# RG-LRU gate products split into 64×64 array tiles, with matching ScalarE gate reads

A Trainium2 kernel in raw Bass, reviewed for correctness before it was run.

## The reference

~~~python
import jax, jax.numpy as jnp
from jax import lax
import numpy as np
D_MODEL = 1024
BATCH = 1
SEQ = 256
DEPTH = 1
HEAD_DIM = 64
N_Q_HEADS = 8
N_KV_HEADS = 2
Q_GROUP = N_Q_HEADS // N_KV_HEADS
Q_WIDTH = N_Q_HEADS * HEAD_DIM
KV_WIDTH = N_KV_HEADS * HEAD_DIM
AXIS_DIM = HEAD_DIM // 2
ROPE_THETA = 10000.0
Q_BLOCK = 128
GRID_W = 64
LRU_WIDTH = D_MODEL
LRU_BLOCKS = 16
LRU_BLOCK_W = LRU_WIDTH // LRU_BLOCKS
CONV_WIDTH = 4
CONV_PAD = (1, 2)
RG_C = 8.0
N_BRANCHES = 2
IN_WIDTH = Q_WIDTH + 2 * KV_WIDTH + 2 * LRU_WIDTH + N_BRANCHES * D_MODEL
SPLITS = (Q_WIDTH, Q_WIDTH + KV_WIDTH, Q_WIDTH + 2 * KV_WIDTH,
          Q_WIDTH + 2 * KV_WIDTH + LRU_WIDTH, Q_WIDTH + 2 * KV_WIDTH + 2 * LRU_WIDTH)
N_EXPERTS = 32
TOP_K = 4
D_FF = D_MODEL
SWIGLU_LIMIT = 7.0
SWIGLU_ALPHA = 1.702
DISPATCH_BLOCK = 256
NORM_EPS = 1e-6
kernel_name = 'hybrid_gqa_rglru_moe_encoder'
def rmsnorm(x, g):
    xf = x.astype(jnp.float32)
    y = xf * lax.rsqrt(jnp.mean(xf * xf, axis=-1, keepdims=True) + NORM_EPS)
    return (y * g.astype(jnp.float32)).astype(x.dtype)
def axial_rope_tables(S, dtype):
    rows = S // GRID_W
    row = jnp.repeat(jnp.arange(rows, dtype=jnp.int32), GRID_W).astype(jnp.float32)
    col = jnp.tile(jnp.arange(GRID_W, dtype=jnp.int32), rows).astype(jnp.float32)
    inv = ROPE_THETA ** (-jnp.arange(0, AXIS_DIM, 2, dtype=jnp.float32) / AXIS_DIM)
    ang_r = row[:, None] * inv[None, :]
    ang_c = col[:, None] * inv[None, :]
    f = lambda a: a[None, :, None, :].astype(dtype)
    return f(jnp.cos(ang_r)), f(jnp.sin(ang_r)), f(jnp.cos(ang_c)), f(jnp.sin(ang_c))
def rotate(x, cos, sin):
    x1, x2 = jnp.split(x, 2, axis=-1)
    return jnp.concatenate([x1 * cos - x2 * sin, x2 * cos + x1 * sin], axis=-1)
def apply_axial_rope(x, tables):
    cos_r, sin_r, cos_c, sin_c = tables
    return jnp.concatenate([rotate(x[..., :AXIS_DIM], cos_r, sin_r),
                            rotate(x[..., AXIS_DIM:], cos_c, sin_c)], axis=-1)
def block_attention(q, k, v):
    B, S = q.shape[0], q.shape[1]
    scale = HEAD_DIM ** -0.5
    qb = q.reshape(B, S // Q_BLOCK, Q_BLOCK, N_KV_HEADS, Q_GROUP, HEAD_DIM)
    qb = jnp.moveaxis(qb, 1, 0)
    def one_block(qblk):
        s = jnp.einsum('bqkgd,bskd->bkgqs', qblk, k).astype(jnp.float32) * scale
        p = jax.nn.softmax(s, axis=-1).astype(v.dtype)
        return jnp.einsum('bkgqs,bskd->bqkgd', p, v)
    o = lax.map(one_block, qb)
    return jnp.moveaxis(o, 0, 1).reshape(B, S, Q_WIDTH)
def depthwise_conv(x, w, b):
    C = x.shape[-1]
    y = lax.conv_general_dilated(x, w[:, None, :].astype(x.dtype), window_strides=(1,),
                                 padding=(CONV_PAD,), dimension_numbers=('NWC', 'WIO', 'NWC'),
                                 feature_group_count=C)
    return y + b
def block_diag(x, w, b):
    B, S, _ = x.shape
    xb = x.reshape(B, S, LRU_BLOCKS, LRU_BLOCK_W)
    y = jnp.einsum('bsnc,ncd->bsnd', xb, w) + b
    return y.reshape(B, S, LRU_WIDTH)
def linear_combine(earlier, later):
    a1, b1 = earlier
    a2, b2 = later
    return a1 * a2, a2 * b1 + b2
def rglru(x, wa, ba, wi, bi, lam, reverse):
    r = jax.nn.sigmoid(block_diag(x, wa, ba)).astype(jnp.float32)
    i = jax.nn.sigmoid(block_diag(x, wi, bi))
    log_a = RG_C * r * jax.nn.log_sigmoid(lam.astype(jnp.float32))
    a = jnp.exp(log_a)
    u = jnp.sqrt(-jnp.expm1(2.0 * log_a)) * (i * x).astype(jnp.float32)
    _, h = lax.associative_scan(linear_combine, (a, u), reverse=reverse, axis=1)
    return h.astype(x.dtype)
def token_mixer(h, w_in, b_in, q_norm_g, k_norm_g, conv_w, conv_b, lru_wa, lru_ba,
                lru_wi, lru_bi, lru_lambda, w_attn_o, w_lru_o, w_out):
    B, S, _ = h.shape
    proj = h @ w_in + b_in
    q, k, v, xr, yr, gate_logits = jnp.split(proj, SPLITS, axis=-1)
    tables = axial_rope_tables(S, h.dtype)
    q = apply_axial_rope(rmsnorm(q.reshape(B, S, N_Q_HEADS, HEAD_DIM), q_norm_g), tables)
    k = apply_axial_rope(rmsnorm(k.reshape(B, S, N_KV_HEADS, HEAD_DIM), k_norm_g), tables)
    v = v.reshape(B, S, N_KV_HEADS, HEAD_DIM)
    attn = block_attention(q, k, v)
    xc = depthwise_conv(xr, conv_w, conv_b)
    lru = (rglru(xc, lru_wa[0], lru_ba[0], lru_wi[0], lru_bi[0], lru_lambda[0], False)
           + rglru(xc, lru_wa[1], lru_ba[1], lru_wi[1], lru_bi[1], lru_lambda[1], True))
    rec = lru * jax.nn.gelu(yr, approximate=True)
    g_attn, g_rec = jnp.split(jax.nn.sigmoid(gate_logits), N_BRANCHES, axis=-1)
    merged = g_attn * (attn @ w_attn_o) + g_rec * (rec @ w_lru_o)
    return merged @ w_out
def moe_ffn(h, w_router, b_router, w_gu, b_gu, w_down, b_down):
    B, S, D = h.shape
    t = h.reshape(B * S, D)
    T = B * S
    A = T * TOP_K
    logits = (t @ w_router + b_router).astype(jnp.float32)
    top_val, top_idx = lax.top_k(logits, TOP_K)
    gates = jax.nn.softmax(top_val, axis=-1).astype(t.dtype)
    e_flat = top_idx.reshape(A).astype(jnp.int32)
    tok_flat = jnp.arange(A, dtype=jnp.int32) // TOP_K
    e_sorted, order = lax.sort((e_flat, jnp.arange(A, dtype=jnp.int32)), num_keys=2)
    tok_sorted = tok_flat[order]
    gate_sorted = gates.reshape(A)[order]
    counts = jnp.bincount(e_flat, length=N_EXPERTS)
    padded = (counts + DISPATCH_BLOCK - 1) // DISPATCH_BLOCK * DISPATCH_BLOCK
    start = jnp.cumsum(counts) - counts
    pend = jnp.cumsum(padded)
    pstart = pend - padded
    dest = pstart[e_sorted] + jnp.arange(A, dtype=jnp.int32) - start[e_sorted]
    n_blocks = (A + N_EXPERTS * (DISPATCH_BLOCK - 1) + DISPATCH_BLOCK - 1) // DISPATCH_BLOCK
    P = n_blocks * DISPATCH_BLOCK
    buf = jnp.zeros((P, D), t.dtype).at[dest].set(t[tok_sorted])
    blk_start = jnp.arange(n_blocks, dtype=jnp.int32) * DISPATCH_BLOCK
    blk_exp = jnp.minimum(jnp.searchsorted(pend, blk_start, side='right'), N_EXPERTS - 1)
    def expert_block(args):
        xb, e = args
        gu = xb @ w_gu[e] + b_gu[e]
        g, u = jnp.split(gu, 2, axis=-1)
        g = jnp.minimum(g, SWIGLU_LIMIT)
        u = jnp.clip(u, -SWIGLU_LIMIT, SWIGLU_LIMIT)
        act = g * jax.nn.sigmoid(SWIGLU_ALPHA * g) * (u + 1.0)
        return act @ w_down[e] + b_down[e]
    out_buf = lax.map(expert_block, (buf.reshape(n_blocks, DISPATCH_BLOCK, D), blk_exp))
    y_sorted = out_buf.reshape(P, D)[dest] * gate_sorted[:, None]
    y = jax.ops.segment_sum(y_sorted, tok_sorted, num_segments=T)
    return y.reshape(B, S, D)
def setup_inputs(seed: int = 0) -> dict:
    key = jax.random.key(seed)
    ks = jax.random.split(key, 24)
    f32 = jnp.float32
    nrm = lambda k, shape, fan_in: jax.random.normal(k, shape, f32) * (fan_in ** -0.5)
    small = lambda k, shape: 0.01 * jax.random.normal(k, shape, f32)
    gain = lambda k, shape: 1.0 + 0.05 * jax.random.normal(k, shape, f32)
    u = jax.random.uniform(ks[13], (DEPTH, 2, LRU_WIDTH), f32, 0.9, 0.999)
    s = u ** (1.0 / RG_C)
    lru_lambda = jnp.log(s) - jnp.log1p(-s)
    return {
        'x': jax.random.normal(ks[0], (BATCH, SEQ, D_MODEL), f32),
        'norm1_g': gain(ks[1], (DEPTH, D_MODEL)),
        'w_in': nrm(ks[2], (DEPTH, D_MODEL, IN_WIDTH), D_MODEL),
        'b_in': small(ks[3], (DEPTH, IN_WIDTH)),
        'q_norm_g': gain(ks[4], (DEPTH, HEAD_DIM)),
        'k_norm_g': gain(ks[5], (DEPTH, HEAD_DIM)),
        'conv_w': nrm(ks[6], (DEPTH, CONV_WIDTH, LRU_WIDTH), CONV_WIDTH),
        'conv_b': small(ks[7], (DEPTH, LRU_WIDTH)),
        'lru_wa': nrm(ks[8], (DEPTH, 2, LRU_BLOCKS, LRU_BLOCK_W, LRU_BLOCK_W), LRU_BLOCK_W),
        'lru_ba': small(ks[9], (DEPTH, 2, LRU_BLOCKS, LRU_BLOCK_W)),
        'lru_wi': nrm(ks[10], (DEPTH, 2, LRU_BLOCKS, LRU_BLOCK_W, LRU_BLOCK_W), LRU_BLOCK_W),
        'lru_bi': small(ks[11], (DEPTH, 2, LRU_BLOCKS, LRU_BLOCK_W)),
        'lru_lambda': lru_lambda,
        'w_attn_o': nrm(ks[14], (DEPTH, Q_WIDTH, D_MODEL), Q_WIDTH),
        'w_lru_o': nrm(ks[15], (DEPTH, LRU_WIDTH, D_MODEL), LRU_WIDTH),
        'w_out': nrm(ks[16], (DEPTH, D_MODEL, D_MODEL), D_MODEL),
        'norm2_g': gain(ks[17], (DEPTH, D_MODEL)),
        'w_router': nrm(ks[18], (DEPTH, D_MODEL, N_EXPERTS), D_MODEL),
        'b_router': small(ks[19], (DEPTH, N_EXPERTS)),
        'w_gu': nrm(ks[20], (DEPTH, N_EXPERTS, D_MODEL, 2 * D_FF), D_MODEL),
        'b_gu': small(ks[21], (DEPTH, N_EXPERTS, 2 * D_FF)),
        'w_down': nrm(ks[22], (DEPTH, N_EXPERTS, D_FF, D_MODEL), D_FF),
        'b_down': small(ks[23], (DEPTH, N_EXPERTS, D_MODEL)),
        'final_g': gain(ks[12], (D_MODEL,)),
    }
def reference(x, norm1_g, w_in, b_in, q_norm_g, k_norm_g, conv_w, conv_b, lru_wa, lru_ba,
              lru_wi, lru_bi, lru_lambda, w_attn_o, w_lru_o, w_out, norm2_g, w_router,
              b_router, w_gu, b_gu, w_down, b_down, final_g):
    for l in range(DEPTH):
        h = rmsnorm(x, norm1_g[l])
        x = x + token_mixer(h, w_in[l], b_in[l], q_norm_g[l], k_norm_g[l], conv_w[l], conv_b[l],
                            lru_wa[l], lru_ba[l], lru_wi[l], lru_bi[l], lru_lambda[l],
                            w_attn_o[l], w_lru_o[l], w_out[l])
        h = rmsnorm(x, norm2_g[l])
        x = x + moe_ffn(h, w_router[l], b_router[l], w_gu[l], b_gu[l], w_down[l], b_down[l])
    return rmsnorm(x, final_g)
_drawn_inputs = setup_inputs
def setup_inputs(seed=0):
    import zlib
    import numpy as np
    out = dict(_drawn_inputs(seed))
    spreads = {}
    factors = {'q_norm_g': 3.595,
     'k_norm_g': 3.316,
     'lru_ba': 22.193,
     'lru_bi': 13.862,
     'b_gu': 8.0,
     'b_down': 8.0}
    for name, (base, spread) in spreads.items():
        noise = np.random.default_rng([zlib.crc32(name.encode()), seed]).standard_normal(out[name].shape)
        drawn = base * np.exp(spread * noise) if base else spread * noise
        out[name] = __import__('jax').numpy.asarray(drawn.astype(out[name].dtype))
    for name, factor in factors.items():
        out[name] = (out[name] * factor).astype(out[name].dtype)
    return out
~~~

## The kernel before

This version passed the check below.

Parts that the change does not touch are left out, as marked.

~~~python
import numpy as np
import concourse.bass as bass
from concourse import mybir
from contextlib import ExitStack
P = 128
D = 1024
TOK = 256
T = TOK // P
KD = D // P
HD = 64
NQ, NKV = 8, 2
NH = NQ + NKV
QW, KVW = NQ * HD, NKV * HD
QKV = QW + 2 * KVW
GRID_W = 64
THETA = 10000.0
EPS = 1e-6
RG_C = 8.0
TAPS, PAD_L, PAD_R = 4, 1, 2
NE, TOPK = 32, 4
FF = 1024
LIMIT, ALPHA = 7.0, 1.702
BANK = 512
CH = 4096
SLOTS = 8
PAIRS = 3
PER = 6
UNROLL = 4
AHEAD = 2
CAP = 64
ROUNDS = TOK // CAP
FAR = 4096.0
WARM = 13
C_G1, C_G2, C_BIN, C_CW, C_CB, C_LB, C_LAM, C_COS, C_SIN, C_BGU, C_WR = (
    0, 8, 16, 48, 80, 88, 120, 136, 264, 392, 904)
C_ALL = C_WR + KD * NE
def encoder_layer(nc, x, consts, squares, rows, pre, w_lru, w_gu, w_down, b_down, out):
    f32, f32r, bf16, i32, u32 = (mybir.dt.float32, mybir.dt.float32r, mybir.dt.bfloat16, mybir.dt.int32,
                                 mybir.dt.uint32)
    ALU, ACT, AX = mybir.AluOpType, mybir.ActivationFunctionType, mybir.AxisListType
    ctx = ExitStack()
    with ctx:
        def sb(name, shape, dt=f32):
            return ctx.enter_context(nc.sbuf_tensor(name, shape, dt))
        def sem(name):
            return ctx.enter_context(nc.semaphore(name))
        twice = [(f"slots{i}", [P, 2 * CH]) for i in range(SLOTS // 2)] + [("lru", [P, 4 * 2048]), ("late", [P, CH]),
                                                                      ("qT", [P, NQ // 2, TOK])]
        with ExitStack() as rounded:
            *pair_r, lru_r, late_r, qT_r = (rounded.enter_context(nc.sbuf_tensor(n + "_r", s, f32r)) for n, s in twice)
# ... lines 51 to 53 left out
        LOWS = 2 * PAIRS
        kn = lambda b: b.rearrange("p (k n) -> p k n", n=TOK)
        hT = kn(ring[LOWS][:, 0:KD * TOK])
        hT_lo, hT_hi = kn(ring_r[LOWS][:, 0:KD * TOK]), kn(wide_r[:, 0:KD * TOK])
        lru_w_sb = ring[LOWS][:, KD * TOK:].rearrange("p (m c n) -> p m c n", m=4, c=4)
        xc = kn(wide[:, KD * TOK:])
        x_sb = sb("x_sb", [P, T, D])
        hn = sb("hn", [P, T, D])
        MARGIN = PAD_L + TOK + PAD_R
# ... lines 63 to 78 left out
        k_twice = pbuf[:, QKV + NH * HD:QKV + NH * HD + T * NKV * P]
        cst = sb("cst", [P, C_ALL])
        sq = sb("sq", [P, 4, P])
        brt = sb("brt", [P, NE])
        small = sb("small", [P, 256])
        ident, upper, ones, slotno = (sq[:, i, :] for i in range(4))
        hb = cst[:, C_BIN + 16:C_BIN + 32]
        gA = hn[:, :, :].rearrange("p t d -> p (t d)").rearrange("p (k n) -> p k n", k=KD)
        col = [0]
# ... lines 88 to 106 left out
        gu_sb, gub = lru[:, 0:1024], lru[:, 1024:2048]
        fin_g, sig = lru[:, 2048:3072], lru[:, 3072:3584]
        qT_flat = qT[:, :, :].rearrange("p a n -> p (a n)")
        xgT = [by_k(lru[:, 4096:4608]), by_k(qT_flat[:, 0:KD * CAP])]
        actT = [by_k(lru[:, 4608:5120]), by_k(lru[:, 3584:4096])]
        xg_sb = qT_flat[:, KD * CAP:2 * KD * CAP]
        pair_out = [lru[:, 5120:6144], lru[:, 6144:7168]]
        sel_next, sel_gate = by_t(lru[:, 7168:7296]), by_t(lru[:, 7296:7552])
        sgT = [by_t(lru[:, 7552:7808]), by_t(lru[:, 7808:8064])]
        NCOL = (ROUNDS + 1) * NE
        tflat = lru[:, 1024:2048]
        x_flat = x_sb[:, :, :].rearrange("p t d -> p (t d)")
        g2 = scratch(KD)
        rank_col = sb("rank_col", [P, T, NCOL])[:, :, :]
        gate = sb("gate", [P, T, NE])[:, :, :]
        logit = tflat[:, 0:64].rearrange("p (t e) -> p t e", t=T)
        top8 = tflat[:, 64:80].rearrange("p (t k) -> p t k", t=T)
        idx_f = tflat[:, 80:96].rearrange("p (t k) -> p t k", t=T)
        ex4 = tflat[:, 96:104].rearrange("p (t k) -> p t k", t=T)
        g4 = tflat[:, 104:112].rearrange("p (t k) -> p t k", t=T)
        nmax, esum, einv = tflat[:, 112:114], tflat[:, 114:116], tflat[:, 116:118]
        hot = tflat[:, 128:384].rearrange("p (t k e) -> p t k e", t=T, k=TOPK)
        hotg = tflat[:, 384:640].rearrange("p (t k e) -> p t k e", t=T, k=TOPK)
        mask = tflat[:, 640:704].rearrange("p (t e) -> p t e", t=T)
        mask_b = tflat[:, 835:867].bitcast(bf16).rearrange("p (t e) -> p t e", t=T)
        ranked = tflat[:, 768:832].rearrange("p (t e) -> p t e", t=T)
        cmax, rnd, rnd2 = tflat[0:1, 832:833], tflat[0:1, 833:834], tflat[0:1, 834:835]
        idx_u = sb("idx_u", [P, T, 8], u32)
        passes = sb("passes", [1, 2], i32)
        x2 = hn
        as_cols = lambda b: b.rearrange("p (q r) -> p q r", r=4)
        x2_cols = lambda t, h: x2[:, t, h * BANK:(h + 1) * BANK].rearrange("p (r q) -> p q r", r=4)
        bdn, gateT = pair_out[1][0:NE, :], sgT[1][0:NE, :, :]
        gv = gub.rearrange("p (j h n) -> p j h n", j=KD, h=2)
        as3 = lambda b: b.rearrange("p (j n) -> p j n", j=KD)
        ps = ctx.enter_context(nc.psum_tensor("ps", [P, 8, BANK], f32))
        def half(bank, h):
            return ps[:, bank, h * TOK:(h + 1) * TOK]
        cst_in, tables_in, sq_in, bias_in, late_in, out_done_dma = (
            sem(n) for n in ("cst_in", "tables_in", "sq_in", "bias_in", "late_in", "out_stored"))
        x_in = [sem(f"x_in{t}") for t in range(T)]
        ident_in, first_half = sem("ident_in"), sem("first_half_in")
        slot_full = [sem(f"slot_full{i}") for i in range(SLOTS)]
        extra_full = [sem(f"extra_full{i}") for i in range(2)]
        half_full = {k: sem(f"half_full{k}") for k in (41, 43, 40)}
        fin_in = sem("fin_g_in")
        router_in = sem("router_weights_in")
        lruw_in = sem("lru_weights_in")
        split_hi, split_lo = sem("chunk_high"), sem("chunk_low")
        h_hi, h_lo = sem("h_high"), sem("h_low")
        lru_free, rec_ok, rec_high, rec_low, attn_high, attn_low = (
            sem(n) for n in ("lru_scaled", "recurrent_ok", "recurrent_high", "recurrent_low", "attn_high", "attn_low"))
        chunk_used = [sem(f"chunk_used{j}") for j in range(PER)]
        gu_done, dn_done = chunk_used[3], chunk_used[5]
        v_step, a_step = sem("v_step"), sem("a_step")
        sq_sum, var_inv, rstd_ok, normed = sem("sq_sum"), sem("var_inv"), sem("rstd_ok"), sem("normed")
        tposed, hT_v = sem("tposed"), sem("hT_v")
        ones_ok, rstd_row, first_high = sem("ones_ok"), sem("rstd_row"), sem("first_h_high")
        group_done, group_read = sem("group_done"), sem("group_read")
        qkv_done, qkv_ok = sem("qkv_done"), sem("qkv_ok")
        conv_ok, conv_half = sem("conv_ok"), sem("conv_half")
        margins = sem("margins")
        gate_ps, gate_read, lru_x, lru_t, lru_w, lru_s, lru_unit = (
            sem(n) for n in ("lru_gate_ps", "lru_gate_read", "lru_exp", "lru_t", "lru_w", "lru_s", "lru_unit"))
        gelu_ok, xT_v, xT_a, wrg_ok, warm_ok = (
            sem(n) for n in ("gelu_ok", "x2T_v", "x2T_a", "router_weights_ok", "warm_ok"))
        tables_ok, scale_ok = sem("rope_tables_ok"), sem("q_scale_ok")
        lam_e, lam_ok, hb_ok = sem("lam_exp"), sem("lam_ok"), sem("half_bias_ok")
        qk_inv, qk_rs, rot_ok, qk_tp, qk_cp = sem("qk_inv"), sem("qk_rs"), sem("rot_ok"), sem("qk_tposed"), sem("qk_copied")
        score_ps, max_ok, exp_ok, prob_ok, pT_ps, pT_ok, pv_ps, attn_ok = (
            sem(n) for n in ("score_ps", "max_ok", "exp_ok", "prob_ok", "probT_ps", "probT_ok", "pv_ps", "attn_ok"))
        branch_ps, merged_ok, mixed_ps, x2_ok = sem("branch_ps"), sem("merged_ok"), sem("mixed"), sem("x2_ok")
        logit_ps, top_ok, ex_ok, mask_ok, rank_ps, gateT_ps, cols_ok, passes_ok, tri_ok = (
# ... lines 180 to 193 left out
        CHUNKS, UNIT = 8, CH // 2
        PLACE = [2 * (c % PAIRS) for c in range(CHUNKS)]
        UNITS = [(8, 0), (8, 1), (9, 0), (9, 1), (10, 0), (10, 1), (11, 0), (11, 1), (13, 0), (13, 1),
                 (12, 0), (12, 1), (14, 0), (14, 1)]
        UNIT_SLOT = [4, 5, 0, 1, 4, 5, 0, 1, LOWS, 4, 5, 0, 1, LOWS]
        UNIT_FREED = [(group_done, 16), (group_done, 16), (group_done, 20), (group_done, 20), (group_done, 26),
                      (group_done, 28), (group_done, 30), (group_done, 32), (gate_ps, 32), (branch_ps, 2),
                      (branch_ps, 3), (branch_ps, 4), (branch_ps, 6), (branch_ps, 7)]
        BR_UNIT, MIX_UNIT = 4, 10
        SLOT_ORDER = [2, 3, 4, 5, 0, 1, LOWS, SLOTS - 1]
        EARLIER = [PLACE.count(s) + UNIT_SLOT.count(s) for s in range(SLOTS - 1)] + [1]
        FREED = {2: (group_done, 24), 4: (branch_ps, KD), 5: (mixed_ps, 1), 0: (mixed_ps, 2), 1: (mixed_ps, 3),
                 LOWS: (mixed_ps, 4)}
        EXTRA = (3, 42)
        HALVES = {41: x_flat, 43: pbuf[:, 0:2048], 40: xr_flat[:, 0:2048]}
        GU_FIRST = [lru[:, 0:1024], lru[:, 5120:6144], lru[:, 2048:3072], lru[:, 3072:4096]]
        SP_UNROLL = 3 * UNROLL
        PE_UNROLL = 4 * UNROLL
        RING_CHUNKS = [k for k in range(PER * SP_UNROLL) if k not in EXTRA]
        SINGLES = len(RING_CHUNKS) - 2
# ... lines 214 to 219 left out
        CONSUMED = ([(group_done, 4), (group_done, 8), (qkv_done, T), (qkv_done, 2 * T)]
                    + [(group_done, 12)])
        IN_CHUNK, Q_CHUNK = [0, 1, 4, 5, 6, 7], 2
        CAST_V, UNIT_CAST_V = (5,), (2, 3)
        SCORES_AT, VALUES_FROM, VALUES_AT = (16, 19, 22, 25), (19, 22, 25, 28), (21, 23, 26, 29)
        def casts_before(c):
            return 2 * sum(b not in CAST_V for b in range(c))
        WIDTH = [KD * 2 * KVW if c == Q_CHUNK + 1 else CH for c in range(CHUNKS)]
# ... lines 228 to 253 left out
        LAST_SLOTS = [SLOT_ORDER[(j - 2 - len(EXTRA)) % SLOTS] for j in range(2)]
        LAST_AFTER = [(nj[0] + (1 if nj[1] < 4 else AHEAD), nj[1]) for nj in (divmod(j - SLOTS, PER) for j in range(2))]
# ... lines 256 to 261 left out
        def _(sp):
# ... lines 263 to 266 left out
            def expert_load(k):
# ... lines 268 to 277 left out
                else:
                    sp.dma_start(slot(s), expert_src(n if j < 4 else n - 1, j)).then_inc(slot_full[s], 16)
            def half_load(dst, k, r, full):
                n, j = step_of(k)
                sp.dma_start(dst, expert_src(n if j < 4 else n - 1, j)[:, r * 2048:(r + 1) * 2048]).then_inc(full, 16)
            def unit_load(u):
                sp.wait_ge(*UNIT_FREED[u])
                dst = kn(unit_whole(u)) if u < BR_UNIT else unit_whole(u)
                sp.dma_start(dst, unit_src(u)).then_inc(slot_full[UNIT_SLOT[u]], 16)
            for c in range(1, CHUNKS):
                if c >= PAIRS:
# ... lines 289 to 296 left out
                if c == 2:
                    sp.dma_start(cst[:, C_COS:C_WR], consts[:, C_COS:C_WR]).then_inc(tables_in, 16)
                    for h in range(2):
                        for b in range(2):
                            of, to = slice(64 * h, 64 * h + 64), slice(b, P, 2)
                            sp.dma_start(g2[to, 4 * h:4 * h + 4],
                                         consts[of, C_G2 + 4 * b:C_G2 + 4 * b + 4]).then_inc(router_in, 16)
                            w, o = 4 * NE, C_WR
                            sp.dma_start(cst[to, o + w * h:o + w * h + w],
                                         consts[of, o + w * b:o + w * b + w]).then_inc(router_in, 16)
                    sp.dma_start(ring[LOWS][:, KD * TOK:], w_lru[0]).then_inc(lruw_in, 16)
                if c == 6:
                    sp.wait_ge(gate_ps, 16)
                    sp.dma_start(ring[LOWS][:, KD * TOK:], w_lru[1]).then_inc(lruw_in, 16)
            for u in range(4):
# ... lines 312 to 371 left out
            for n in range(2 * T):
                t, cols = n // 2, slice((n % 2) * BANK, (n % 2 + 1) * BANK)
                sp.wait_ge(fin_ok, n + 1)
                sp.dma_start(out[t * P:(t + 1) * P, cols], x_sb[:, t, cols]).then_inc(out_done_dma, 16)
            sp.wait_ge(out_done_dma, 16 * 2 * T)
        @block.scalar
        def _(act):
            act.dma_start(ident, squares[:, 0, :]).then_inc(ident_in, 16)
            act.dma_start(cst[:, 0:C_COS], consts[:, 0:C_COS]).then_inc(cst_in, 16)
            def sum_squares(junk, src, t):
                nc.scalar.activation(junk[:, t, :], src[:, t, :], ACT.Square,
                                     accum_out=ssum[:, t:t + 1]).then_inc(sq_sum, 1)
            def root(turn, tiles):
# ... lines 385 to 392 left out
                w = WIDTH[c] // 2
                for i in parts:
                    if c == 0:
                        act.wait_ge(*((first_half, 16), landed(0))[i])
                    nc.scalar.activation(high(c)[:, i * w:(i + 1) * w], whole(c)[:, i * w:(i + 1) * w],
                                         ACT.Copy).then_inc(split_hi, 1)
            def unit_split_high(u):
                act.wait_ge(*unit_landed(u))
                nc.scalar.activation(unit_high(u), unit_whole(u), ACT.Copy).then_inc(split_hi, 1)
            def group(i):
                act.wait_ge(group_done, i + 1 if i < 4 else i // 2 * 2 + 2)
                src = half(4 + i, 0) if i < 4 else half(4 + (i // 2) % 2, i % 2)
                if i < 8:
                    if i == 0:
                        act.wait_ge(margins, 1)
                        act.wait_ge(hb_ok, 2)
                    nc.scalar.activation(xr[:, i, PAD_L:PAD_L + TOK], src, ACT.Identity,
                                         bias=cst[:, C_BIN + i:C_BIN + i + 1]).then_inc(group_read, 1)
                elif i < 16:
                    nc.scalar.activation(gelu[:, i - 8, :], src, ACT.Identity,
                                         bias=cst[:, C_BIN + i:C_BIN + i + 1]).then_inc(group_read, 1)
                else:
                    dst = gA[:, i - 16, :] if i < 24 else gR[:, i - 24, :]
                    if i == 24:
                        act.wait_ge(conv_ok, KD)
                    nc.scalar.activation(dst, src, ACT.Tanh, scale=0.5,
                                         bias=hb[:, i - 16:i - 15]).then_inc(group_read, 1)
            def lru_gates(u, blocks):
                if u == 1 and blocks[0] == 0:
                    act.wait_ge(lru_unit, 1)
                for c in blocks:
                    for m in range(4):
                        n = 16 * u + 4 * c + m
                        act.wait_ge(gate_ps, n // 2 * 2 + 2)
                        dst = (lruR if m % 2 == 0 else lruI)[:, (m // 2 * 4 + c) * TOK:(m // 2 * 4 + c + 1) * TOK]
                        b = C_LB + m * 8 + 4 * u + c
                        nc.scalar.activation(dst, half(6 + (n % 4) // 2, n % 2), ACT.Tanh, scale=0.5,
                                             bias=cst[:, b:b + 1]).then_inc(gate_read, 1)
            def lru_decay(u, part):
                blocks = [((4 * d + c) * TOK, 8 * d + 4 * u + c) for d in range(2) for c in range(4)]
                if part == 0:
                    act.wait_ge(gate_read, 16 * (u + 1))
                    act.wait_ge(lam_ok, 1)
                if part == 0:
                    for o, k in blocks:
                        nc.scalar.activation(lruA[:, o:o + TOK], lruR[:, o:o + TOK], ACT.Exp, scale=lam_h[:, k:k + 1],
                                             bias=lam_h[:, k:k + 1]).then_inc(lru_x, 1)
                elif part == 1:
                    act.wait_ge(lru_x, 9 * u + 8)
                    nc.scalar.activation(lruE, lruA, ACT.Square).then_inc(lru_x, 1)
                else:
                    act.wait_ge(lru_x, 9 * (u + 1))
                    for o, k in blocks:
                        nc.scalar.activation(lruR[:, o:o + TOK], lruR[:, o:o + TOK], ACT.Tanh, scale=lam_h[:, k:k + 1],
                                             bias=lam_h[:, k:k + 1]).then_inc(lru_t, 1)
            def lru_root(u):
                act.wait_ge(lru_w, u + 1)
                nc.scalar.activation(lruE, lruE, ACT.Sqrt, scale=-0.25).then_inc(lru_s, 1)
            def copy_qk():
                for j in range(2):
                    act.wait_ge(qk_tp, j + 1)
                    nc.scalar.activation(qT[:, 2 * j:2 * j + 2, :].rearrange("p a n -> p (a n)"), ps[:, j, :],
                                         ACT.Copy).then_inc(qk_cp, 1)
                act.wait_ge(qk_tp, 3)
                nc.scalar.activation(kT[:, :, :].rearrange("p a n -> p (a n)"), ps[:, 2, :], ACT.Copy).then_inc(qk_cp, 1)
            load_sqrt_table(1)
            for t in range(T):
                act.wait_ge(x_in[t], 16)
                sum_squares(hn, x_sb, t)
            root(1, slice(0, T))
            act.dma_start(sq[:, 1:, :], squares[:, 1:, :]).then_inc(sq_in, 16)
            split_high(0, [0])
            act.wait_ge(hT_v, 4)
            nc.scalar.activation(hT_hi[:, 0:4], hT[:, 0:4], ACT.Copy).then_inc(first_high, 1)
            split_high(0, [1])
            split_high(1)
            act.wait_ge(lam_e, 1)
            nc.scalar.activation(lam_t[1], lam_t[0], ACT.Exp, scale=-1.0).then_inc(lam_e, 1)
            for i in range(4):
                group(i)
# ... lines 473 to 497 left out
            def pair_exps(j):
# ... lines 499 to 501 left out
                for a in range(2):
                    for t in range(T):
                        b, h = a * T + t, t * NH + 2 * j + a
                        nc.scalar.activation(prob[:, a, t, :], ps[:, a, t * TOK:(t + 1) * TOK], ACT.Exp,
                                             bias=neg_max[:, b:b + 1], scale=q_scale[:, h:h + 1],
                                             accum_out=exp_sum[:, b:b + 1]).then_inc(exp_ok, 1)
            def pair_probs(j):
# ... lines 509 to 516 left out
            def recurrent_high(u):
                if u == 0:
                    act.wait_ge(lru_free, 2)
                act.wait_ge(rec_ok, u + 1)
                nc.scalar.activation(rec_hi[u], xc[:, 4 * u:4 * u + 4, :], ACT.Copy).then_inc(rec_high, 1)
            def attention_high():
                act.wait_ge(attn_ok, NQ // 2)
# ... lines 524 to 561 left out
            for t in range(T):
# ... lines 563 to 565 left out
                nc.scalar.activation(x2T[:, t, 4:8, :].rearrange("p k n -> p (k n)"), ps[:, 5, :],
                                     ACT.Copy).then_inc(xT_a, 1)
                root(2 + t, slice(t, t + 1))
            for t in range(T):
                act.wait_ge(top_ok, t + 1)
                nc.scalar.activation(ex4[:, t, :], top8[:, t, 0:TOPK], ACT.Exp, bias=nmax[:, t:t + 1],
                                     accum_out=esum[:, t:t + 1]).then_inc(ex_ok, 1)
            def at_least(sem_, value):
# ... lines 574 to 583 left out
            def step(n, i, first=False, last=False):
# ... lines 585 to 591 left out
                at_least(g_ok, n + 1)
                nc.scalar.activation(as3(sig), gv[:, :, 0, :], ACT.Sigmoid, scale=ALPHA).then_inc(sig_ok, 1)
                if not first:
                    down_copy(n - 1, (i - 1) % UNROLL)
# ... lines 596 to 615 left out
        def _(dve):
# ... lines 617 to 646 left out
            inverse_variance(ssum, T)
            def high_part(dst, whole):
                return nc.vector.tensor_copy(dst, whole)
            def low_part(dst, whole, hi):
                return nc.vector.tensor_tensor(dst, whole, hi.bitcast(f32), ALU.subtract)
            def split_high(c):
# ... lines 653 to 759 left out
            def lru_input(u):
                dve.wait_ge(gate_read, 16 * (u + 1))
                for d in range(2):
                    link(nc.vector.scalar_tensor_tensor(out=rows(lruI)[:, d], in0=rows(lruI)[:, d], scalar=1.0,
# ... lines 764 to 784 left out
            def recurrent_branch(u):
# ... lines 786 to 788 left out
                cs = slice(4 * u, 4 * u + 4)
                nc.vector.tensor_tensor(xc[:, cs, :], xc[:, cs, :], gelu[:, cs, :], ALU.mult).then_inc(rec_ok, 1)
            def recurrent_low(u):
                dve.wait_ge(rec_high, u + 1)
                cs = slice(4 * u, 4 * u + 4)
                low_part(rec_lo[:, cs, :], xc[:, cs, :], rec_hi[u]).then_inc(rec_low, 1)
            def attention_low():
                dve.wait_ge(attn_high, 1)
# ... lines 797 to 824 left out
            def pair_attn(j):
                dve.wait_ge(pv_ps, j + 1)
                nc.vector.tensor_copy(attnT[:, j, :], half(6 + j % 2, 0)).then_inc(attn_ok, 1)
            pair_max(0)
            split_low(7)
# ... lines 830 to 955 left out
            def column(n):
                return slice(n, n + 1) if isinstance(n, int) else bass.ds(dve.snap(n), 1)
            def select(n):
                dve.wait_ge(xg_ps, value(n))
# ... lines 960 to 962 left out
            def step(n, i, last=False):
# ... lines 964 to 980 left out
                if isinstance(n, int):
                    bias = cst[:, C_BGU + 16 * n:C_BGU + 16 * (n + 1)]
                else:
                    bias = cst[:, bass.ds(dve.snap((n & (NE - 1)) * 16) + C_BGU, 16)]
                tp0 = 6 if isinstance(n, int) and n == 0 else 4
                nc.vector.tensor_tensor(gub.rearrange("p (j n) -> p j n", j=16),
                                        ps[:, tp0:tp0 + 2, :].rearrange("p b (j n) -> p (b j) n", n=CAP),
                                        bias.unsqueeze(2).to_broadcast([P, 16, CAP]), ALU.add).then_inc(tp_read, 1)
                dve.wait_ge(tp_read, n1)
                nc.vector.tensor_scalar(gv[:, :, 0, :], gv[:, :, 0, :], LIMIT, None, ALU.min).then_inc(g_ok, 1)
# ... lines 991 to 1011 left out
            for t in range(T):
                inverse_variance(ssum[:, t:t + 1], 2 * T + t + 1)
                dve.wait_ge(rstd_ok, 4 + t)
                for h in range(2):
                    cols = slice(h * BANK, (h + 1) * BANK)
                    nc.vector.scalar_tensor_tensor(out=x_sb[:, t, cols], in0=ps[:, 2 * t + h, :], scalar=rstd[:, t:t + 1],
                                                   in1=fin_g[:, cols], op0=ALU.mult, op1=ALU.mult).then_inc(fin_ok, 1)
        @block.gpsimd
        def _(pool):
            pool.wait_ge(bias_in, 48)
            pool.wait_ge(tables_in, 16)
            halves = lambda b: b.rearrange("p t (a b i) -> p t a b i", a=2, b=2)
            cos_in, sin_in = (cst[:, o:o + T * HD].rearrange("p (t d) -> p t d", t=T) for o in (C_COS, C_SIN))
            for gain, cos, sin in ((gain_q, cos_q, sin_q), (gain_k, cos_k, sin_k)):
                nc.gpsimd.tensor_tensor(cos, cos_in, gain.unsqueeze(1).to_broadcast([P, T, HD]),
                                        ALU.mult).then_inc(tables_ok, 1)
                other = gain.rearrange("p (a b i) -> p a b i", a=2, b=2)
                for b in range(2):
                    nc.gpsimd.tensor_tensor(halves(sin)[:, :, :, b], halves(sin_in)[:, :, :, b],
                                            other[:, :, 1 - b].unsqueeze(1).to_broadcast([P, T, 2, HD // 4]),
                                            ALU.mult).then_inc(tables_ok, 1)
        @block.tensor
        def _(pe):
            def chunk_in(c):
                pe.wait_ge(split_lo, c + 1)
            def product(dst, sides, start=True, stop=True, ahead=()):
                for q, (a, b) in enumerate(((0, 0), (1, 0), (0, 1))):
                    for signal, value in (ahead[q] if ahead else ()):
                        pe.wait_ge(signal, value)
                    for k, (st, mv) in enumerate(sides):
                        ins = nc.tensor.matmul(dst, st[a], mv[b], start=start and q == 0 and k == 0,
                                               stop=stop and q == 2 and k == len(sides) - 1)
                return ins
# ... lines 1045 to 1048 left out
            def transposes(rows):
                for t in range(T):
                    pe.wait_ge(x_in[t], 16)
                    for k in range(KD):
                        o = (k % 2) * TOK + t * P
                        ins = nc.tensor.transpose(ps[:, k // 2, o:o + P], rows[:, t, k::KD], ident)
                        if t == T - 1:
                            ins.then_inc(tposed, 1)
            def rstd_rows():
                pe.wait_ge(ones_ok, 1)
                for t in range(T):
                    pe.wait_ge(normed, t + 1)
                    cols = slice(t * P, (t + 1) * P)
                    ins = nc.tensor.matmul(half(*rstd_ps)[:, cols], all_ones, diag[:, cols], start=True, stop=True)
                ins.then_inc(rstd_row, 1)
            def group(i):
# ... lines 1065 to 1068 left out
                        chunk_in(c)
                else:
                    u, per = (i - 24) // 2, 2
                    w = unit(u, KD)
                    if i % per == 0:
                        pe.wait_ge(*unit_low_ok(u))
                pe.wait_ge(group_read, i // 2 * 2 - 2)
                cols = slice((i % per) * P, (i % per + 1) * P)
                product(half(4 + (i // 2) % 2, i % 2),
                        [([b[:, k, cols] for b in w], (hT_hi[:, k, :], hT_lo[:, k, :])) for k in range(KD)]
                        ).then_inc(group_done, 1)
            def first_groups():
                w = chunk(0, KD)
                for q, (a, b, ks) in enumerate(((0, 0, range(4)), (0, 0, range(4, KD)), (0, 1, range(KD)), (1, 0, range(KD)))):
                    if q < 2:
                        pe.wait_ge(split_hi, q + 1)
                        pe.wait_ge(*((first_high, 1), (h_hi, 1))[q])
                    if q == 2:
                        pe.wait_ge(h_lo, 1)
                    if q == 3:
                        pe.wait_ge(split_lo, 1)
                    for i in range(4):
                        for k in ks:
                            ins = nc.tensor.matmul(half(4 + i, 0), w[a][:, k, i * P:(i + 1) * P],
                                                   (hT_hi, hT_lo)[b][:, k, :],
                                                   start=(q == 0 and k == 0), stop=(q == 3 and k == KD - 1))
                        if q == 3:
                            ins.then_inc(group_done, 1)
            def lru_gate_products(u, blocks):
                pe.wait_ge(lruw_in, 16 * (u + 1))
                for c in [4 * u + b for b in blocks]:
                    pe.wait_ge(conv_ok, c + 1)
                    for m in range(4):
                        n = 4 * c + m
                        if n >= 4:
                            pe.wait_ge(gate_read, n // 2 * 2 - 2)
                        nc.tensor.matmul(half(6 + (n % 4) // 2, n % 2), lru_w_sb[:, m, c % 4, :], xc[:, c, :],
                                         start=True, stop=True).then_inc(gate_ps, 1)
            pe.wait_ge(ident_in, 16)
            transposes(x_sb)
            rstd_rows()
            for _ in range(WARM):
                nc.tensor.transpose(ps[:, 7, 0:P], ident, ident)
            first_groups()
            for i in range(4, 8):
                group(i)
            for part in range(2):
                chunk_in(Q_CHUNK + part)
                w = chunk(Q_CHUNK + part, KD)
                n_col = QW if part == 0 else 2 * KVW
                for t in range(T):
                    toks = slice(t * P, (t + 1) * P)
                    product(ps[:, 2 * t + part, 0:n_col],
                            [((hT_hi[:, k, toks], hT_lo[:, k, toks]), [b[:, k, :] for b in w]) for k in range(KD)]
                            ).then_inc(qkv_done, 1)
            lru_gate_products(0, range(4))
            for i in range(8, 14):
                group(i)
            pe.wait_ge(rot_ok, T)
            kd = k_twice.rearrange("p (t g n) -> p t g n", t=T, g=NKV)
            for j in range(2):
                for jj in range(2):
                    for t in range(T):
                        a = 2 * j + jj
                        ins = nc.tensor.transpose(ps[:, j, jj * TOK + t * P:jj * TOK + (t + 1) * P],
                                                  qkv[:, t, a * P:(a + 1) * P], ident)
                ins.then_inc(qk_tp, 1)
            for g in range(NKV):
                for t in range(T):
                    ins = nc.tensor.transpose(ps[:, 2, g * TOK + t * P:g * TOK + (t + 1) * P], kd[:, t, g, :], ident)
            ins.then_inc(qk_tp, 1)
            for i in range(14, 16):
                group(i)
            def scores(j):
                if j >= 1:
                    pe.wait_ge(exp_ok, 2 * T * j)
                for t in range(T):
                    for a in range(2):
                        rs = slice(64 * a, 64 * a + 64)
                        ins = nc.tensor.matmul(ps[:, a, t * TOK:(t + 1) * TOK], qT[rs, j, t * P:(t + 1) * P],
                                               kT[rs, 2 * j // (NQ // NKV), :], start=True, stop=True)
                ins.then_inc(score_ps, 1)
            def prob_transposes(j):
# ... lines 1152 to 1154 left out
                for a in range(2):
                    for kt in range(T):
                        for t in range(T):
                            ins = nc.tensor.transpose(ps[:, 2 + a, kt * TOK + t * P:kt * TOK + (t + 1) * P],
                                                      prob[:, a, t, kt * P:(kt + 1) * P], ident)
                ins.then_inc(pT_ps, 1)
            def values(j):
                o = QW + KVW + 2 * j // (NQ // NKV) * HD
                pe.wait_ge(pT_ok, j + 1)
                if j == 0:
                    pe.wait_ge(gate_read, 32)
                if j >= 2:
                    pe.wait_ge(attn_ok, j - 1)
                for kt in range(T):
                    for a in range(2):
                        ins = nc.tensor.matmul(ps[64 * a:64 * a + 64, 6 + j % 2, 0:TOK],
                                               qkv[:, kt, o:o + HD], probT[:, a, kt, :],
                                               start=(kt == 0), stop=(kt == T - 1))
# ... lines 1173 to 1185 left out
            BLOCKS = UNIT // P
            w_br = [unit(u, BLOCKS) for u in range(BR_UNIT, MIX_UNIT)]
            def branches(g):
# ... lines 1189 to 1195 left out
                if g == 0:
                    pe.wait_ge(group_read, 30)
                    product(half(4, 1), recurrent, ahead=(
                        ((rec_high, 2), unit_high_ok(u)), (unit_low_ok(u),), ((rec_low, 2),)))
                    product(half(4, 0), attention, ahead=(((attn_high, 1),), (), ((attn_low, 1),))
                            ).then_inc(branch_ps, 1)
                    return
                if g == 1:
                    pe.wait_ge(group_read, 32)
                product(half(4 + g % 2, 1), recurrent, ahead=((unit_high_ok(u),), (unit_low_ok(u),), ()))
                u = BR_UNIT + (first + 11) // BLOCKS
                product(half(4 + g % 2, 0), attention, ahead=((unit_high_ok(u),), (unit_low_ok(u),), ())
                        ).then_inc(branch_ps, 1)
            ENDS = 6
            def mix_bank(n, c):
                w = unit(MIX_UNIT + c // 2, 2)
                toks, o = slice(n // 2 * P, (n // 2 + 1) * P), (n % 2) * BANK
                return product(ps[:, n, :], [((merged_hi[:, c, toks], merged_lo[:, c, toks]),
                                              [b[:, c % 2, o:o + BANK] for b in w])],
# ... lines 1215 to 1237 left out
            def second_transposes(t):
# ... lines 1239 to 1241 left out
                for k in range(KD):
                    o = (k % 4) * P
                    bank = 4 + 2 * t if k < 4 else 5
                    ins = nc.tensor.transpose(ps[:, bank, o:o + P], x2[:, t, k * P:(k + 1) * P], ident)
                    if k % 4 == 3:
                        ins.then_inc(tposed, 1)
            def logits(t, ks):
                for k in ks:
                    if k == 0:
                        pe.wait_ge(xT_v, t + 1)
                    if k == 4:
                        pe.wait_ge(xT_a, t + 1)
                    ins = nc.tensor.matmul(ps[:, 4 + 2 * t, 0:NE], x2T[:, t, k, :], wrg[:, k, :],
                                           start=(k == 0), stop=(k == KD - 1))
                if k == KD - 1:
                    ins.then_inc(logit_ps, 1)
            upper_b, ones_b = tri[:, 0, :], tri[:, 1, :]
            def ranks(t):
                pe.wait_ge(mask_ok, t + 1)
                if t == 0:
                    nc.tensor.matmul(ps[:, 4, 0:NE], upper_b, mask_b[:, 0, :], start=True, stop=True).then_inc(rank_ps, 1)
                    return
                nc.tensor.matmul(ps[:, 5, 0:NE], ones_b, mask_b[:, 0, :], start=True, stop=False)
# ... lines 1265 to 1444 left out
            for n in range(2 * T):
                scatter(1, n, last=True).then_inc(y_ok, 1)
def _layouts(a):
    w_in = a["w_in"][0].reshape(P, KD, -1)
# ... lines 1449 to 1468 left out
    colm = np.tile(np.arange(GRID_W), rows).astype(f32)
# ... lines 1470 to 1480 left out
    squares = np.stack([np.eye(P), np.triu(np.ones((P, P)), 1), np.ones((P, P)),
                        np.tile(np.arange(CAP), (P, P // CAP))], axis=1).astype(f32)
    one_row = np.concatenate([a["b_in"][0][:QKV], np.tile(a["q_norm_g"][0], NQ), np.tile(a["k_norm_g"][0], NKV), a["b_router"][0],
# ... lines 1484 to 1487 left out
def kernel(**inputs):
# ... lines 1489 to 1493 left out
    for name, a in arrays.items():
        a = np.ascontiguousarray(a)
        feed[f"in_{name}_dram"] = a
        args.append(nc.dram_tensor(f"in_{name}_dram", a.shape, mybir.dt.from_np(a.dtype), kind="ExternalInput").ap())
    args.append(nc.dram_tensor("out_0_dram", (TOK, D), mybir.dt.float32, kind="ExternalOutput").ap())
# ... lines 1499 to 1502 left out
~~~

## The change

The RG-LRU gate weights are block diagonal with 64-wide blocks, so each 128×128 gate matmul spends half of its multiplies on zeros. The change issues each product as two 64×64 matmuls. Even gates use the diagonal tiles of the PE array and odd gates use the off-diagonal tiles, so that the four tiles can work side by side. ScalarE undoes the swapped halves of the odd gates by reading each PSUM half into the partitions where its channels belong, while the semaphore counts stay as they were.

~~~diff
--- before.py
+++ after.py
@@ -139,8 +139,11 @@
         bdn, gateT = pair_out[1][0:NE, :], sgT[1][0:NE, :, :]
         gv = gub.rearrange("p (j h n) -> p j h n", j=KD, h=2)
         as3 = lambda b: b.rearrange("p (j n) -> p j n", j=KD)
         ps = ctx.enter_context(nc.psum_tensor("ps", [P, 8, BANK], f32))
+        def gate_rows(m, h):
+            q = h if m % 2 == 0 else 1 - h
+            return slice(64 * q, 64 * q + 64)
         def half(bank, h):
             return ps[:, bank, h * TOK:(h + 1) * TOK]
         cst_in, tables_in, sq_in, bias_in, late_in, out_done_dma = (
             sem(n) for n in ("cst_in", "tables_in", "sq_in", "bias_in", "late_in", "out_stored"))
@@ -425,10 +428,17 @@
                         n = 16 * u + 4 * c + m
                         act.wait_ge(gate_ps, n // 2 * 2 + 2)
                         dst = (lruR if m % 2 == 0 else lruI)[:, (m // 2 * 4 + c) * TOK:(m // 2 * 4 + c + 1) * TOK]
                         b = C_LB + m * 8 + 4 * u + c
-                        nc.scalar.activation(dst, half(6 + (n % 4) // 2, n % 2), ACT.Tanh, scale=0.5,
-                                             bias=cst[:, b:b + 1]).then_inc(gate_read, 1)
+                        src = half(6 + (n % 4) // 2, n % 2)
+                        if m % 2 == 0:
+                            nc.scalar.activation(dst, src, ACT.Tanh, scale=0.5, bias=cst[:, b:b + 1]).then_inc(gate_read, 1)
+                            continue
+                        for h in range(2):
+                            head = slice(64 * h, 64 * h + 64)
+                            ins = nc.scalar.activation(dst[head, :], src[gate_rows(m, h), :], ACT.Tanh, scale=0.5,
+                                                       bias=cst[head, b:b + 1])
+                        ins.then_inc(gate_read, 1)
             def lru_decay(u, part):
                 blocks = [((4 * d + c) * TOK, 8 * d + 4 * u + c) for d in range(2) for c in range(4)]
                 if part == 0:
                     act.wait_ge(gate_read, 16 * (u + 1))
@@ -1101,10 +1111,13 @@
                     for m in range(4):
                         n = 4 * c + m
                         if n >= 4:
                             pe.wait_ge(gate_read, n // 2 * 2 - 2)
-                        nc.tensor.matmul(half(6 + (n % 4) // 2, n % 2), lru_w_sb[:, m, c % 4, :], xc[:, c, :],
-                                         start=True, stop=True).then_inc(gate_ps, 1)
+                        for h in range(2):
+                            head, to = slice(64 * h, 64 * h + 64), gate_rows(m, h)
+                            ins = nc.tensor.matmul(half(6 + (n % 4) // 2, n % 2)[to, :], lru_w_sb[head, m, c % 4, head],
+                                                   xc[head, c, :], start=True, stop=True)
+                        ins.then_inc(gate_ps, 1)
             pe.wait_ge(ident_in, 16)
             transposes(x_sb)
             rstd_rows()
             for _ in range(WARM):
~~~

## The check

The check is the build for the chip, then a run in the instruction-level simulator with its race detector on. The run must end, and the outputs must be finite and agree with the reference within bounds. The ways it can end:

A. it passes
B. a data race: two accesses to the same memory (SBUF, PSUM or DRAM) that nothing orders, a PSUM bank conflict among them
C. a semaphore race: a wait that different increments can meet, or an increment or clear that is not ordered with a wait and can change what the wait sees
D. deadlock or hang: instructions wait on each other for ever, whether the build finds the cycle, the simulator stops, or the run times out
E. NaN or inf turns up in an output or on the way
F. wrong values: finite, but they differ from the reference by more than the check allows
G. a read of memory that was never written or still holds another tile's data, or an access out of bounds
H. the build refuses the kernel: no space, an operand or instruction that the hardware rules do not allow, or a check of the builder such as low-precision accumulation
I. the chip stops the program with an error

## The review, before the run

**Array tiles against PSUM banks (least trusted).** `half(6 + (n % 4) // 2, n % 2)` puts m=0 and m=1 in bank 6 (columns 0–255 and 256–511) and m=2 and m=3 in bank 7. `gate_rows` gives these writes for bank 6:

- m=0, h=0: rows 0–63, partitions 0–63.
- m=0, h=1: rows 64–127, partitions 64–127.
- m=1, h=0: rows 0–63, partitions 64–127.
- m=1, h=1: rows 64–127, partitions 0–63.

The second and third matmuls are neighbours in the stream. They use different row tiles and write the same bank and the same two quadrants. The first and fourth do the same on partitions 0–63, and m=2 and m=3 repeat the pattern in bank 7.

Nothing separates them. `pe.wait_ge(gate_read, n // 2 * 2 - 2)` has the same value for both members of a pair, and for c=0 it is skipped. Different halves of the bank do not help. The Trainium skill (PSUM page) says that two TensorE writes from different row tiles into one bank × quadrant collide, and that software must keep them apart. Each matmul here writes 256 fp32 columns, far above the size at which the error was measured.

The old code used the whole array for each product, so its successive products could not overlap in this way. `scores` already has 64-row tiles, but row tile `a` always writes bank `a`. `values` puts two column tiles in one bank, but with all 128 rows and disjoint partitions. Only the new code mixes row tiles within one bank and quadrant. Using the diagonal for every m, or giving odd m the other bank, would avoid it.

**Counts, safe.** `gate_ps` still rises once per (c, m), 32 in all, on the h=1 matmul. Matmuls finish in program order, and `scores` relies on the same single increment across row tiles. `gate_read` also rises once per m, for odd m after the second activation. Thresholds 16 and 32, and the `w_lru[1]` reload after `gate_ps` 16, keep their meaning.

**PE against ScalarE, safe.** ScalarE waits for `n // 2 * 2 + 2`, so both products of a bank are finished before it reads. PE returns to bank 6 at n=4 after `gate_read` 2. The first odd-gate activation has no increment of its own. It is covered by the second only through in-order completion on ScalarE, which is a smaller doubt.

**Written bits, safe.** Every product has `start=True, stop=True`. A later start clears bits, not the data in the other half of the bank. No accumulation stays open.

**Values, safe on the visible code.** `lru_w_sb[head, m, c % 4, head]` picks the diagonal block, and `xc[head, c, :]` supplies the matching inputs. For odd m, block h lands in half 1−h. `src[gate_rows(m, h), :]` reads it back into `dst[head, :]` with `bias=cst[head, b:b + 1]`, so channel and bias agree. This needs the hidden packing to be block diagonal in natural order, which the 64-wide reference blocks suggest. The dropped terms are zeros.

**Shapes and legality.** Stationary is [64, 64], moving is [64, 256] and output is [64, 256]. Starts are 0 or 64, which are legal tile positions. The odd activation reads PSUM at one half and writes SBUF at the other. Its only SBUF input is the bias, and the start-partition refusal on the VectorE page does not list activations. All partitions of both halves are written before they are read, so no NaN fill is exposed.

**Deadlock.** No wait was added and no increment was lost.

The outcome turns on whether the detector treats row tiles as concurrent writers of a bank. The kernel has no wait that would excuse the overlap.

Chances: A 33%, B 53%, C 1%, D 1%, E 1%, F 4%, G 1%, H 4%, I 2%.

Forecast: B.

## The result

The version failed with a data race.

~~~text
PsumBankConflict: PSUM bank conflict (core 0): PE WRITE(ps) and the earlier PE WRITE(ps) both use PSUM bank 6, partitions 64-95, and nothing orders them: the earlier instruction is PE instruction #321 and engine PE is only synchronized with PE instructions through #175. PSUM collision: two Tensor Engine matmuls from different row tiles (stationary operands at SBUF partitions 64 and 0, tiling mode 64x64) write the same PSUM bank quadrant (partitions 64-127 and 64-127) without ordering. The PE array runs different row tiles of one tiling mode concurrently; on trn2 this is NRT error 1004 (PSUM_COLLISION) at 4 or more fp32 columns per matmul and silently wrong sums at 1-2 columns. Order the two with a semaphore wait, or put them on different banks. (neuron-cc's scheduler fences such pairs, in a pass concourse does not run; Tile serializes the accesses to each PSUM bank.)
Prior Instruction I-2641 :  PE Matmult out=[dt.float32@ps_set+265216:[[4096, 64], [1, 256]]] in=[dt.float32@slots3_set+530432:[[8192, 64], [1, 256]], dt.float32@slots3_set+526400:[[8192, 64], [1, 64]]] start_tensor_calc=True stop_tensor_calc=True tile_size=(64, 64) tile_position=(64, 64)  update:S[lru_gate_ps]++1
Current Instruction I-2642 :  PE Matmult out=[dt.float32@ps_set+265472:[[4096, 64], [1, 256]]] in=[dt.float32@slots3_set+6144:[[8192, 64], [1, 256]], dt.float32@slots3_set+2560:[[8192, 64], [1, 64]]] start_tensor_calc=True stop_tensor_calc=True tile_size=(64, 64) tile_position=(0, 64) 
~~~

## The repair

A later version passed the same check. Against the failing version:

~~~diff
--- before.py
+++ after.py
@@ -420,22 +420,22 @@
                         act.wait_ge(conv_ok, KD)
                     nc.scalar.activation(dst, src, ACT.Tanh, scale=0.5,
                                          bias=hb[:, i - 16:i - 15]).then_inc(group_read, 1)
             def lru_gates(u, blocks):
                 if u == 1 and blocks[0] == 0:
                     act.wait_ge(lru_unit, 1)
                 for c in blocks:
                     for m in range(4):
                         n = 16 * u + 4 * c + m
-                        act.wait_ge(gate_ps, n // 2 * 2 + 2)
+                        act.wait_ge(gate_ps, n // 4 * 4 + 4)
                         dst = (lruR if m % 2 == 0 else lruI)[:, (m // 2 * 4 + c) * TOK:(m // 2 * 4 + c + 1) * TOK]
                         b = C_LB + m * 8 + 4 * u + c
-                        src = half(6 + (n % 4) // 2, n % 2)
+                        src = half(6 + m % 2, m // 2)
                         if m % 2 == 0:
                             nc.scalar.activation(dst, src, ACT.Tanh, scale=0.5, bias=cst[:, b:b + 1]).then_inc(gate_read, 1)
                             continue
                         for h in range(2):
                             head = slice(64 * h, 64 * h + 64)
                             ins = nc.scalar.activation(dst[head, :], src[gate_rows(m, h), :], ACT.Tanh, scale=0.5,
                                                        bias=cst[head, b:b + 1])
                         ins.then_inc(gate_read, 1)
             def lru_decay(u, part):
@@ -1105,22 +1105,22 @@
                         if q == 3:
                             ins.then_inc(group_done, 1)
             def lru_gate_products(u, blocks):
                 pe.wait_ge(lruw_in, 16 * (u + 1))
                 for c in [4 * u + b for b in blocks]:
                     pe.wait_ge(conv_ok, c + 1)
                     for m in range(4):
                         n = 4 * c + m
                         if n >= 4:
-                            pe.wait_ge(gate_read, n // 2 * 2 - 2)
+                            pe.wait_ge(gate_read, n // 4 * 4)
                         for h in range(2):
                             head, to = slice(64 * h, 64 * h + 64), gate_rows(m, h)
-                            ins = nc.tensor.matmul(half(6 + (n % 4) // 2, n % 2)[to, :], lru_w_sb[head, m, c % 4, head],
+                            ins = nc.tensor.matmul(half(6 + m % 2, m // 2)[to, :], lru_w_sb[head, m, c % 4, head],
                                                    xc[head, c, :], start=True, stop=True)
                         ins.then_inc(gate_ps, 1)
             pe.wait_ge(ident_in, 16)
             transposes(x_sb)
             rstd_rows()
             for _ in range(WARM):
                 nc.tensor.transpose(ps[:, 7, 0:P], ident, ident)
             first_groups()
             for i in range(4, 8):
@@ -1128,20 +1128,21 @@
             for part in range(2):
                 chunk_in(Q_CHUNK + part)
                 w = chunk(Q_CHUNK + part, KD)
                 n_col = QW if part == 0 else 2 * KVW
                 for t in range(T):
                     toks = slice(t * P, (t + 1) * P)
                     product(ps[:, 2 * t + part, 0:n_col],
                             [((hT_hi[:, k, toks], hT_lo[:, k, toks]), [b[:, k, :] for b in w]) for k in range(KD)]
                             ).then_inc(qkv_done, 1)
-            lru_gate_products(0, range(4))
             for i in range(8, 14):
+                if i < 12:
+                    lru_gate_products(0, [i - 8])
                 group(i)
             pe.wait_ge(rot_ok, T)
             kd = k_twice.rearrange("p (t g n) -> p t g n", t=T, g=NKV)
             for j in range(2):
                 for jj in range(2):
                     for t in range(T):
                         a = 2 * j + jj
                         ins = nc.tensor.transpose(ps[:, j, jj * TOK + t * P:jj * TOK + (t + 1) * P],
                                                   qkv[:, t, a * P:(a + 1) * P], ident)
~~~

## Which parts matter

Each of these was run through the same check:

- only the part of the repair at lines 429 to 432 (from `act.wait_ge(gate_ps, n // 2 * 2 + 2)`) of the failing version: failed with a data race, as before
- only the part of the repair at lines 1114 to 1117 (from `pe.wait_ge(gate_read, n // 2 * 2 - 2)`) of the failing version: failed with a data race ("PsumBankConflict: PSUM bank conflict (core 0): Activation READ(ps) and the earlier PE WRITE(ps) both use PSUM bank 6, partitions 0-31, and nothing orders them: the earlier instruction is PE instruction #324 and engine Activation is only synchronized with PE instructions through #323. Two engines may not access one 2048-byte PSUM bank within the same 32-partition quadrant at the same time, reads included and whether or not their bytes overlap (here partitions 0-63 on PE and 0-127 on Activation): the bank is one single-ported RAM per partition and the hard")
- only the part of the repair at lines 1137 to 1139 (from `lru_gate_products(0, range(4))`) of the failing version: failed with a data race, as before
- the repair without its part at lines 429 to 432 (from `act.wait_ge(gate_ps, n // 2 * 2 + 2)`) of the failing version: failed with a data race ("PsumBankConflict: PSUM bank conflict (core 0): Activation READ(ps) and the earlier PE WRITE(ps) both use PSUM bank 6, partitions 0-31, and nothing orders them: the earlier instruction is PE instruction #324 and engine Activation is only synchronized with PE instructions through #323. Two engines may not access one 2048-byte PSUM bank within the same 32-partition quadrant at the same time, reads included and whether or not their bytes overlap (here partitions 0-63 on PE and 0-127 on Activation): the bank is one single-ported RAM per partition and the hard")
- the repair without its part at lines 1114 to 1117 (from `pe.wait_ge(gate_read, n // 2 * 2 - 2)`) of the failing version: failed with a data race, as before
- the repair without its part at lines 1137 to 1139 (from `lru_gate_products(0, range(4))`) of the failing version: passed the check

## Why

**The fault.** Two changed lines cause it together. `gate_rows` sets `q = h if m % 2 == 0 else 1 - h`, so even gates use the diagonal tiles and odd gates the off-diagonal tiles. The destination `half(6 + (n % 4) // 2, n % 2)[to, :]` still puts an even gate and the odd gate after it in the two column halves of one bank.

The order on the PE for c=0, bank 6, is:

- m=0, h=0: row tile 0, partitions 0–63.
- m=0, h=1: row tile 64, partitions 64–127.
- m=1, h=0: row tile 0, partitions 64–127.
- m=1, h=1: row tile 64, partitions 0–63.

The second and third are the reported pair. The prior output offset is 265216 = 64·4096 + 6·512, which is partition 64, bank 6, column 0. The current one, 265472, is 256 columns further on. The stationary offsets, 64·8192 + 2112 and 2560, fit `lru_w_sb` at m=0, h=1 and m=1, h=0 with block 0. The tile positions are (64, 64) and (0, 64), so the row tiles differ and the PSUM partitions are the same. Only the prior one carries `lru_gate_ps`, as the code has it after h=1.

Nothing on the PE stands between them. `if n >= 4` skips the only wait in the loop over m, and later that wait has one value for both members of a pair. By the same mapping, m=0 h=0 and m=1 h=1, and likewise m=2 and m=3 in bank 7, write one bank and quadrant from different row tiles with no wait between them. The run stopped at the first pair.

**The repair.** `half(6 + m % 2, m // 2)` puts m=0 and m=2 in bank 6 and m=1 and m=3 in bank 7. Among the gate products, bank 6 then gets only diagonal tiles and bank 7 only off-diagonal ones, so these products write partitions 0–63 of a bank from one row tile and partitions 64–127 from the other. That removes the overlap rather than hiding it. The ScalarE line `src = half(6 + m % 2, m // 2)` must follow the layout.

Bank 6 is now complete only after the third product and bank 7 after the fourth, and the repair waits for all four with `act.wait_ge(gate_ps, n // 4 * 4 + 4)`. The runs without the ScalarE part show why. PE #321 is m=0 h=1, so #323 is m=1 h=1 and #324 is m=2 h=0. The old wait for `gate_ps` 2 covers up to #323 and lets ScalarE read bank 6 while #324 writes it.

On the PE side, the new layout needs the read of m=2 before bank 6 is rewritten. The old wait at n=4 asked for `gate_read` 2, while m=2's read is the third increment. `n // 4 * 4` asks for 4. No run separates this wait from the bank change beside it.

**What is unrelated.** Moving `lru_gate_products(0, [i - 8])` into the group loop is not part of the cure. The repair passes without it, and alone it fails as before. It gives the PE group products between gate blocks, now that a block must wait for all reads of the one before.

**Not settled.** Each of the two needed parts was run only whole, so the exact minimum inside them is not shown. Using the diagonal for every m in the old layout might also work; not run. The values of the failing version were never compared. The repaired version keeps its weight slices and half swap and passes, which supports them.

## On a chip

It would do harm on trn2. The Trainium skill (PSUM page) reports that two TensorE writes from different row tiles of one tiling mode into one bank × quadrant raise error 1004 at four or more fp32 columns, and these products write 256. The tool message says the same; no chip run is shown.

## The review in hindsight

The review found the fault and the exact pair. The deciding step was to list row tile and output partitions for m=0 and m=1 and note that "The second and third matmuls are neighbours in the stream", then to see that the `gate_read` wait is skipped for c=0 and equal within a pair. It also set aside the existing tiled code in `scores` and `values` for reasons the code bears out.

One flaw lies in the suggested remedy. "giving odd m the other bank" is the bank assignment the repair uses if it means bank 6 for even m and bank 7 for odd m. Read as swapping the two banks for odd m in the old formula, it would put m=1 and m=2 together in bank 7 and mix row tiles again. The review also offered it without saying that both waits depend on which products share a bank. With the PE layout changed and the ScalarE part left as it was, the check failed with an Activation read of bank 6 against a PE write. Its line that ScalarE is safe because `n // 2 * 2 + 2` finishes "both products of a bank" was right for the version reviewed, but it does not carry over to the repair's layout.

## What to carry to other kernels

When a full-array matmul is split into row tiles, list for each small matmul its row tile, its PSUM bank and its output partitions. Two matmuls with different row tiles of one tiling mode and the same bank and quadrant, neighbours or not, need the later one ordered after the earlier one's completion, for example by a semaphore wait or an explicit drain, or a layout that no longer mixes them, such as different banks; disjoint columns do not help. When products move to other banks, recompute every wait that guards a bank, because each read must be ordered against every write that shares its bank and quadrant, whether the reader waits for the writer or the writer for the reader.
